# A change to a kernel

A Trainium2 kernel in Tile. Each change is traced through the code before it is run; then its result is given, and at the end why.

## The inputs

From the reference program:

~~~python
D_MODEL = 1024
BATCH = 1
SEQ = 256
DEPTH = 1
N_MEM = 256
EPS = 1e-6
MLSTM_HEADS = 4
MLSTM_HEAD_DIM = D_MODEL // MLSTM_HEADS
MLSTM_DIM = MLSTM_HEADS * MLSTM_HEAD_DIM
MLSTM_CHUNK = 128
CONV_WIDTH = 4
SGU_GROUPS = 8
SGU_GROUP_DIM = D_MODEL // SGU_GROUPS
SGU_DIM = SGU_GROUPS * SGU_GROUP_DIM
SGU_CHUNK = 128
N_BRANCH = 2
IN_WIDTHS = (2 * MLSTM_DIM, MLSTM_DIM, MLSTM_DIM, MLSTM_HEADS, MLSTM_HEADS, SGU_DIM, SGU_DIM, N_BRANCH * D_MODEL)
IN_DIM = sum(IN_WIDTHS)
SPLIT_POINTS = tuple(int(s) for s in np.cumsum(IN_WIDTHS)[:-1])
XATTN_HEADS = 4
XATTN_HEAD_DIM = D_MODEL // XATTN_HEADS
XATTN_DIM = XATTN_HEADS * XATTN_HEAD_DIM
MOE_GROUPS = 4
EXPERTS_PER_GROUP = 8
N_EXPERTS = MOE_GROUPS * EXPERTS_PER_GROUP
MOE_TOPK = 2
EXPERT_FF = D_MODEL // 2
MOE_BLOCK = 128
GRID_W = 64
CTX_LEN = 256
D_HYENA = 512
HYENA_ORDER = 2
FILTER_EMB = 33
FILTER_WIDTH = 64
FILTER_TARGET = 1e-2
FAST_DECAY_PCT = 0.3
SLOW_DECAY_PCT = 1.5
N_HEADS = 4
HEAD_DIM = 64
def setup_inputs(seed=0):
    out = dict(first_inputs(seed))
    for name, value in second_inputs(seed + 1).items():
        if name != "x":
            out[name + "_2"] = value
    return out
def setup_inputs(seed=0):
    import zlib
    import numpy as np
    out = dict(_drawn_inputs(seed))
    spreads = {}
    factors = {'norm_mix_g': 3.42,
     'b_gate': 8.0,
     'conv_b': 48.899,
     'mh_norm_g': 4.691,
     'sgu_norm_g': 5.064,
     'b_s': 4.104,
     'norm_x_g': 7.07,
     'norm_mem_g': 8.0,
     'b_rg': 64.0,
     'b_re': 37.744,
     'norm_f_g': 8.532,
     'b_ada_2': 3.325,
     'g_mix_post_2': 34.407,
     'g_ffn_pre_2': 2.725,
     'g_ffn_post_2': 36.074,
     'hy_conv_b_2': 28.69,
     'hy_f_b1_2': 18.183,
     'hy_f_b2_2': 19.125,
     'hy_f_b3_2': 4.639,
     'hy_f_freq_2': 25.343,
     'lambda_q1_2': 3.177,
     'lambda_k1_2': 170.824,
     'att_subln_g_2': 39.624,
     'norm_moe_g': 8.0,
     'w_rg': 3.051,
     'w_re': 3.004,
     'w1': 2.82,
     'g_mix_pre_2': 2.772,
     'hy_f_w1_2': 3.161,
     'hy_f_w2_2': 2.89,
     'hy_f_w3_2': 3.025,
     'lambda_q2_2': 8.0,
     'lambda_k2_2': 64.0}
    for name, (base, spread) in spreads.items():
        noise = np.random.default_rng([zlib.crc32(name.encode()), seed]).standard_normal(out[name].shape)
        drawn = base * np.exp(spread * noise) if base else spread * noise
        out[name] = __import__('jax').numpy.asarray(drawn.astype(out[name].dtype))
    for name, factor in factors.items():
        out[name] = (out[name] * factor).astype(out[name].dtype)
    return out
~~~

## The kernel

This version passes the check below. Parts that the changes do not touch are left out, as marked.

~~~python
import math
from contextlib import ExitStack
import numpy as np
import concourse.bass as bass
import concourse.tile as tile
from concourse import mybir
F32 = mybir.dt.float32
F32R = mybir.dt.float32r
BF16 = mybir.dt.bfloat16
I32 = mybir.dt.int32
AF = mybir.ActivationFunctionType
OP = mybir.AluOpType
AX = mybir.AxisListType
PSUM = bass.MemoryType.PSUM
P = 128
D = 1024
# ... lines 17 to 25 left out
WIDE = ("x", "mem", "w_in", "w_out", "w_xq", "w_xkv", "w_xo", "w1", "w3", "w2", "mh_norm_g", "sgu_norm_g", "b_gate", "b_if",
# ... lines 27 to 30 left out
def layout(inp):
# ... lines 32 to 36 left out
    g["l_wif"] = blocks(a["w_in"][0][:, 4096:4104])
    g["l_wr"] = blocks(np.concatenate([a["w_rg"][0], a["w_re"][0]], 1))
    g["l_br"] = np.concatenate([a["b_rg"][0], a["b_re"][0]])[None]
    g["l_wsT"] = a["w_s"][0].transpose(2, 0, 1)
# ... lines 41 to 79 left out
def body(nc, tc, I, out, dbg=None):
    with ExitStack() as ctx:
        _body(nc, tc, I, out, ctx, dbg or {})
def _body(nc, tc, I, out, ctx, dbg):
    V, A, G, T = nc.vector, nc.scalar, nc.gpsimd, nc.tensor
# ... lines 85 to 87 left out
    wk = ctx.enter_context(tc.tile_pool(name="wk", bufs=1))
    ps = ctx.enter_context(tc.tile_pool(name="ps", bufs=1, space=PSUM))
    def pool(name, side=None):
        kw = {"side": side} if side else {}
        return tc.tile_pool(name=name, bufs=1, reuse_waits="tile", **kw)
# ... lines 93 to 123 left out
    def wloads(wsrc, c0, n, KB=8):
        return [wload(wsrc[kb * P:(kb + min(4, KB - kb)) * P, c0:c0 + n], min(4, KB - kb), n) for kb in range(0, KB, 4)]
    def bcast(pl, src, n, off=0, eng=None, name=None, **kw):
        t = pl.tile([P, n], F32, name=name or "bc", **kw)
        (eng or nc.gpsimd).dma_start(t, bass.AP(tensor=src.tensor, offset=src.offset + off, ap=[[0, P], [1, n]]))
        return t
# ... lines 130 to 135 left out
    G.memset(nhalf, -0.5)
    w_in = I["w_in"][0]
    w_qk0 = [wtile(4, 512), wtile(4, 512)]
    def w_qk(k):
        return w_qk0[k // 4][:, k % 4:k % 4 + 2, :], w_in[k * P:(k + 2) * P, 0:512].rearrange("(k p) n -> p k n", p=P)
# ... lines 141 to 145 left out
    A.activation(wk.tile([P, 8], F32, name="warm", tag="rs8", bufs=4), nhalf, AF.Copy)
# ... lines 147 to 152 left out
    x = cst.tile([P, 2, D], F32, name="x")
# ... lines 154 to 159 left out
    bif = bcast(cst, I["b_if"], 8, name="bif")
    after, pend, last = [], [], {}
    def rsq(ss, k, mul, name="rs", pl=None):
# ... lines 163 to 166 left out
        G.tensor_scalar(r, ss, mul, EPS, op0=OP.mult, op1=OP.add)
        last["pool"] = G.tensor_tensor(r, r, nhalf[:, :k], op=OP.pow)
        return r
    def junk():
        return wk.tile([P, D], BF16, name="junk", tag="junk", bufs=1)
# ... lines 172 to 176 left out
    def hilo(hi, lo, src, sc=1.0):
        A.activation(hi, src, AF.Copy, scale=sc)
        V.scalar_tensor_tensor(lo, src, sc, f(hi), op0=OP.mult, op1=OP.subtract)
    def lo_of(lo, hi, src, g_, b):
        tb = wk.tile([P, S], F32, name="tb", tag="tb", bufs=1)[:, :lo.shape[1]]
        V.tensor_scalar(tb, src, g_, b, op0=OP.mult, op1=OP.add)
        V.tensor_tensor(lo, tb, f(hi), op=OP.subtract)
    def rows_of(dst, gcol):
        for hf in range(2):
            p = smp("rbc")
            for k in range(4):
                T.matmul(p[:, k * P:(k + 1) * P], gcol[:, 4 * hf + k:4 * hf + k + 1].to_broadcast([P, P]), ident,
# ... lines 189 to 196 left out
    def tr_split(src, KB, gcol=None, sc=1.0, bcol=None, hl=None, name="t", g="A"):
        hi, lo = hl if hl else (xTt(name + "h", g), xTt(name + "l", g))
        for kk in range(0, KB, 2):
# ... lines 200 to 203 left out
            for j in range(2):
# ... lines 205 to 207 left out
                else:
                    last["hi"] = A.activation(hi[:, k, :], pv[:, j, :], AF.Identity, bias=bcol[:, k:k + 1], scale=gcol[:, k:k + 1])
                    lo_of(lo[:, k, :], hi[:, k, :], pv[:, j, :], gcol[:, k:k + 1], bcol[:, k:k + 1])
        return hi, lo
    def split(w, n, place=None):
# ... lines 213 to 217 left out
        with tc.issue_after(last["sq"].ins) if "sq" in last else ExitStack():
            last["act"] = A.activation(h[:, :n], w, AF.Copy)
        last["dve"] = V.tensor_tensor(l[:, :n], w, f(h[:, :n]), op=OP.subtract)
        return h, l
    def dense(xh, xl, KB, ws, n, consume, ahead=None, tail=0):
        accs = [acc(), acc()]
        def products(k, t, h, l):
            s = slice(t * P, (t + 1) * P)
            p = accs[t][:, :n]
            T.matmul(p, xh[:, k, s], h[:, :n], start=k == 0, stop=False)
            T.matmul(p, xh[:, k, s], l[:, :n], start=False, stop=False)
            T.matmul(p, xl[:, k, s], h[:, :n], start=False, stop=k == KB - 1)
        held = []
        for k in range(KB):
            if ahead:
                ahead(k)
            held.append((k, split(ws[k // 4][:, k % 4, :], n)))
            if pend:
                pend.pop(0)()
            if k < KB - tail:
                for t in range(2):
                    products(k, t, *held[-1][1])
                held.pop()
            if k % 4 == 3 and after:
                after.pop(0)()
        for t in range(2):
            for k, hl in held:
                products(k, t, *hl)
            consume(t, accs[t][:, :n])
    def dense_T(xh, xl, KB, ws, n, consume, ahead=None):
        nb = n // P
        accs = [acc().rearrange("p (b s) -> p b s", b=2) for _ in range(0, nb, 2)]
        for k in range(KB):
            if ahead:
                ahead(k)
            h, l = split(ws[k // 4][:, k % 4, :], n)
            if pend:
                pend.pop(0)()
            for b in range(nb):
                s = slice(b * P, (b + 1) * P)
                p = accs[b // 2][:, b % 2, :]
                T.matmul(p, h[:, s], xh[:, k, :], start=k == 0 and b % 2 == 0, stop=False)
                T.matmul(p, h[:, s], xl[:, k, :], start=False, stop=False)
                T.matmul(p, l[:, s], xh[:, k, :], start=False, stop=k == KB - 1 and b in (nb - 1, b // 2 * 2 + 1))
            if k % 4 == 3 and after:
                after.pop(0)()
        for i, p in enumerate(accs):
            consume(i, p[:, :min(2, nb - 2 * i), :])
    def dense_tm(xh, xl, chunks, places, done=None):
        sp, i_ = [], 0
        for ws, n, _ in chunks:
            sp.append([])
            for k in range(8):
                sp[-1].append(split(ws[k // 4][:, k % 4, :], n, places[i_]))
                i_ += 1
        for t in range(2):
            s = slice(t * P, (t + 1) * P)
            for (ws, n, consume), hl in zip(chunks, sp):
                p = acc()[:, :n]
                for k, (h, l) in enumerate(hl):
                    T.matmul(p, xh[:, k, s], h[:, :n], start=k == 0, stop=False)
                    T.matmul(p, xh[:, k, s], l[:, :n], start=False, stop=False)
                    T.matmul(p, xl[:, k, s], h[:, :n], start=False, stop=k == 7)
                    if k % 4 == 3 and after:
                        after.pop(0)()
# ... lines 283 to 286 left out
        def place():
            return [pl.tile([P, 512], F32R, name=nm, tag=nm, bufs=bufs) for nm in ("sh", "sl")]
        return [place] * n
    def tr_t(src, t, hi, lo, gcol, bcol):
        s = slice(t * P, (t + 1) * P)
        for kk in (0, 4):
            p = tpp()
            for j in range(4):
                T.transpose(p[:, j * P:(j + 1) * P], src[:, (kk + j) * P:(kk + j + 1) * P], ident)
            for j in range(4):
                k = kk + j
                pj = p[:, j * P:(j + 1) * P]
                A.activation(hi[:, k, s], pj, AF.Identity, bias=bcol[:, k:k + 1], scale=gcol[:, k:k + 1])
                lo_of(lo[:, k, s], hi[:, k, s], pj, gcol[:, k:k + 1], bcol[:, k:k + 1])
    def copy_to(dst, **kw):
        def c(t, p):
            A.activation(dst[:, t, :], p, AF.Copy, **{k: v[:, t:t + 1] for k, v in kw.items()})
        return c
    mx = mixctx.enter_context(pool("mx"))
    def big(name, shape=(P, 2, D)):
        return mx.tile(list(shape), F32, name=name, tag="big", bufs=6)
    xh, xl = xTt("xmh", "A"), xTt("xml", "A")
    def x_hilo(k):
        hilo(xh[:, k, :], xl[:, k, :], xT0[:, k, :], col["norm_mix_g"][:, k:k + 1])
    for k in range(2):
        x_hilo(k)
    cbm = mx.tile([P, I["c_b"].shape[1]], F32, name="cbm")
    nc.sync.dma_start(cbm, I["c_b"])
    triu, maskT, maskN, sel127, nident = (cbm[:, k * P:(k + 1) * P] for k in range(5))
    rx = rsq(sumsq(x), 2, 1.0 / D, name="rx", pl=mx)
    rxh = mx.tile([P, 2], F32, name="rxh")
    V.tensor_scalar(rxh, rx, 0.5, None, op0=OP.mult)
    adac = cst.tile([P, 48, 2], F32, name="adac")
    mods = cst.tile([P, 7, 8], F32, name="mods")
    bada = col["b_ada_2"]
    def cond(pl, names):
        t = pl.tile([P, len(names), D], F32, name="cb")
        for i_, nm in enumerate(names):
            nc.gpsimd.dma_start(t[:, i_, :], bass.AP(tensor=I[nm].tensor, offset=I[nm].offset, ap=[[0, P], [1, D]]))
        return t
    def ada_steps(cb, n0, n1, k, tile_, ahead):
        w = {}
        ns = list(range(n0, n1, k))
        def load(i_):
            if i_ < len(ns):
                w[i_] = tile_()
                nc.gpsimd.dma_start(w[i_], I["l_waT"][ns[i_] * P:(ns[i_] + k) * P, :].rearrange("(k p) n -> p k n", p=P))
        def first():
            with tc.issue_after(last["act"].ins):
                A.activation(cb, cb, AF.Silu)
            with tc.issue_after(last["pool"].ins):
                for i_ in range(ahead):
                    load(i_)
        def step(i_):
            for b in range(k):
                n = ns[i_] + b
                for r_ in range(cb.shape[1]):
                    with tc.issue_after(last["dve"].ins):
                        V.scalar_tensor_tensor(junk(), w[i_][:, b, :], 1.0, cb[:, r_, :], op0=OP.mult, op1=OP.mult,
                                               accum_out=adac[:, n, r_:r_ + 1])
            load(i_ + ahead)
        return [first] + [lambda i_=i_: step(i_) for i_ in range(len(ns))]
    def make_mods():
        for r_ in range(2):
            V.tensor_tensor(adac[:, 0:16, r_], adac[:, 0:16, r_], bada[:, 0:16], op=OP.add)
            V.scalar_tensor_tensor(mods[:, r_, :], adac[:, 8:16, r_], 1.0, col["g_mix_pre_2"], op0=OP.add, op1=OP.mult)
            V.tensor_copy(mods[:, 5 + r_, :], adac[:, 0:8, r_])
    def make_mods2():
        V.tensor_tensor(adac[:, 16:40, 0], adac[:, 16:40, 0], bada[:, 16:40], op=OP.add)
        V.scalar_tensor_tensor(mods[:, 2, :], adac[:, 32:40, 0], 1.0, col["g_ffn_pre_2"], op0=OP.add, op1=OP.mult)
        V.tensor_tensor(mods[:, 3, :], adac[:, 16:24, 0], col["g_mix_post_2"], op=OP.mult)
    def make_mods3():
        V.tensor_tensor(adac[:, 40:48, 0], adac[:, 40:48, 0], bada[:, 40:48], op=OP.add)
        V.tensor_tensor(mods[:, 4, :], adac[:, 40:48, 0], col["g_ffn_post_2"], op=OP.mult)
    def none():
        pass
    with tc.issue_after(last["pool"].ins):
        cb = cond(mx, ("c_2", "c_ctx_2"))
    steps = ada_steps(cb, 0, 16, 1, lambda: wk.tile([P, 1, D], F32, name="waT", tag="xTB", bufs=2), 2)
    ada = [steps[0]] + [none] * 2
# ... lines 367 to 372 stand in the diff
        p = smp("row")
        for t in range(2):
            T.matmul(p[:, t * P:(t + 1) * P], src[:, t:t + 1].to_broadcast([P, P]), ident, start=True, stop=True)
        V.tensor_copy(dst, p[:, :S])
    def qk_chunk(ch):
        def c_qk(i_, p):
            if (ch, i_) == (0, 0):
                row_of(rxr, rx)
            qn = mx.tile([P, 2, S], F32, name="qn", tag="qn", bufs=2)
            def first():
                V.tensor_tensor(qn, p, rxr[:, None, :].to_broadcast([P, 2, S]), op=OP.mult)
            def conv(j):
                blk = ch * 4 + 2 * i_ + j
                pv = qn[:, j, :]
                y = mx.tile([P, S], F32, name="cy", tag="cy", bufs=3)
                A.activation(y, pv, AF.Identity, bias=cbc[:, blk:blk + 1], scale=cwc[:, 48 + blk:49 + blk])
                for tap_ in (2, 1, 0):
                    sh = 3 - tap_
                    V.scalar_tensor_tensor(y[:, sh:], pv[:, :S - sh], cwc[:, 16 * tap_ + blk:16 * tap_ + blk + 1],
                                           y[:, sh:], op0=OP.mult, op1=OP.add)
                A.activation((qT if blk < 8 else kT)[:, blk % 8, :], y, AF.Silu)
# ... lines 394 to 399 stand in the diff
    V.tensor_tensor(whl[:, :, 8:16], wif, f(whl[:, :, 0:8]), op=OP.subtract)
    def gate_logits():
        pz = smp("pz")
        for k in range(8):
            T.matmul(pz[0:16, :S], whl[:, k, :], xh[:, k, :], start=k == 0, stop=False)
            T.matmul(pz[0:8, :S], whl[:, k, 0:8], xl[:, k, :], start=False, stop=k == 7)
        zT = mx.tile([16, S], F32, name="zT")
        V.tensor_copy(zT, pz[0:16, :S])
        p = tpp()
        for t in range(2):
            T.transpose(p[:, 16 * t:16 * t + 16], zT[:, t * P:(t + 1) * P], ident[0:16, 0:16])
        pv = p[:, 0:32].rearrange("p (t n) -> p t n", t=2)
        zl = mx.tile([P, 2, 8], F32, name="zl")
        V.tensor_copy(zl, pv[:, :, 8:16])
        V.tensor_tensor(z, pv[:, :, 0:8], zl, op=OP.add)
        for t in range(2):
            V.scalar_tensor_tensor(z[:, t, :], z[:, t, :], rx[:, t:t + 1], bif, op0=OP.mult, op1=OP.add)
    qT, kT = big("qT", (P, 8, S)), big("kT", (P, 8, S))
    qk_chunk(0)
    gate_logits()
    zi, zf = z[:, :, 0:4], z[:, :, 4:8]
    sp = mx.tile([P, 2, 4], F32, name="sp")
    V.scalar_tensor_tensor(sp, zf, -1.0, zf, op0=OP.mult, op1=OP.max)
    A.activation(sp, sp, AF.Exp, scale=-1.0)
    A.activation(sp, sp, AF.Ln, bias=1.0)
    lf = mx.tile([P, 2, 4], F32, name="lf")
    V.scalar_tensor_tensor(lf, zf, 0.0, sp, op0=OP.min, op1=OP.subtract)
    pb = smp("pb")
    T.matmul(pb[:, :8], triu, lf.rearrange("p c h -> p (c h)"), start=True, stop=True)
    b_ = mx.tile([P, 2, 4], F32, name="b_")
    V.tensor_copy(b_.rearrange("p c h -> p (c h)"), pb[:, :8])
    a_ = mx.tile([P, 2, 4], F32, name="a_")
    V.tensor_tensor(a_, zi, b_, op=OP.subtract)
    cm = mx.tile([P, 2, 4], F32, name="cm")
    for c in range(2):
        pa = smp("pa")
        for h in range(4):
            T.matmul(pa[:, h * P:(h + 1) * P], a_[:, c, h:h + 1].to_broadcast([P, P]), ident, start=True, stop=True)
        am = mx.tile([P, 4, P], F32, name="am", tag="am", bufs=1)
        V.tensor_tensor(am, pa.rearrange("p (h s) -> p h s", h=4), maskN[:, None, :].to_broadcast([P, 4, P]), op=OP.add)
        V.tensor_reduce(cm[:, c, :], am, AX.X, OP.max)
    M_ = mx.tile([P, 2, 4], F32, name="M_")
    mt = mx.tile([P, 2, 4], F32, name="mt")
    V.tensor_scalar(M_[:, 0, :], cm[:, 0, :], 0.0, None, op0=OP.max)
    V.tensor_tensor(mt[:, 0, :], b_[:, 0, :], M_[:, 0, :], op=OP.add)
    pl_ = smp("pl")
    T.matmul(pl_[:, 0:4], sel127, M_[:, 0, :], start=True, stop=True)
    T.matmul(pl_[:, 4:8], sel127, mt[:, 0, :], start=True, stop=True)
    ml = mx.tile([P, 2, 4], F32, name="ml")
    V.tensor_copy(ml.rearrange("p c h -> p (c h)"), pl_[:, :8])
    V.tensor_tensor(M_[:, 1, :], cm[:, 1, :], ml[:, 1, :], op=OP.max)
    V.tensor_tensor(mt[:, 1, :], b_[:, 1, :], M_[:, 1, :], op=OP.add)
    ex = mx.tile([P, 2, 4], F32, name="ex")
    V.tensor_tensor(ex[:, 0, :], a_[:, 0, :], ml[:, 0, :], op=OP.subtract)
    V.tensor_tensor(ex[:, 1, :], ml[:, 1, :], M_[:, 1, :], op=OP.subtract)
    A.activation(ex, ex, AF.Exp)
    em = mx.tile([P, 2, 4], F32, name="em")
    A.activation(em, mt, AF.Exp, scale=-1.0)
    ws, iw = ex[:, 0, :], ex[:, 1, :]
    DT = []
    for c in range(2):
        pm = smp("pm")
        for h in range(4):
            T.matmul(pm[:, h * P:(h + 1) * P], M_[:, c, h:h + 1].to_broadcast([P, P]), nident, start=True, stop=True)
        dt = mx.tile([P, 4, P], F32, name="dt%d" % c)
        V.tensor_tensor(dt, pm.rearrange("p (h s) -> p h s", h=4), maskT[:, None, :].to_broadcast([P, 4, P]), op=OP.add)
        for h in range(4):
# ... lines 467 to 488 stand in the diff
        psd = smp("psd")
        s = slice(c * P, (c + 1) * P)
        for h in range(4):
            for db in range(2):
                T.matmul(psd[:, h * P:(h + 1) * P], kT[:, 2 * h + db, s], qT[:, 2 * h + db, s], start=db == 0, stop=db == 1)
        sd = mx.tile([P, 4, P], F32, name="sd%d" % c)
        V.scalar_tensor_tensor(sd, psd.rearrange("p (h s) -> p h s", h=4), 1.0 / 16, DT[c], op0=OP.mult, op1=OP.mult)
        SD.append(sd)
    for h in range(4):
        pk = tpp()
        for db in range(2):
            T.transpose(pk[:, db * P:(db + 1) * P], kT[:, 2 * h + db, 0:P], ident)
        kw = mx.tile([P, 256], F32, name="kw", tag="kw", bufs=2)
        V.tensor_scalar(kw, pk[:, :256], ws[:, h:h + 1], 1.0 / 16, op0=OP.mult, op1=OP.mult)
        C = mx.tile([P, 2, 257], F32, name="C", tag="C", bufs=2)
        for db in range(2):
            pc = smp("pc")
            T.matmul(pc[:, :257], kw[:, db * P:(db + 1) * P], vv[:, 0, h, :], start=True, stop=True)
            A.activation(C[:, db, :], pc[:, :257], AF.Copy)
        pn = smp("pn0")
        T.matmul(pn[:, :257], SD[0][:, h, :], vv[:, 0, h, :], start=True, stop=True)
        A.activation(num[:, 0, h, :], pn[:, :257], AF.Copy)
        pi = smp("pi")
        for db in range(2):
            T.matmul(pi[:, :257], qT[:, 2 * h + db, P:S], C[:, db, :], start=db == 0, stop=db == 1)
        it = mx.tile([P, 257], F32, name="it", tag="it", bufs=1)
        A.activation(it, pi[:, :257], AF.Copy, scale=iw[:, h:h + 1])
        pn = smp("pn1")
        T.matmul(pn[:, :257], SD[1][:, h, :], vv[:, 1, h, :], start=True, stop=True)
        V.tensor_tensor(num[:, 1, h, :], pn[:, :257], it, op=OP.add)
    dd = mx.tile([P, 8], F32, name="dd")
    den = num[:, :, :, 256:257].rearrange("p c h o -> p (c h o)")
    V.scalar_tensor_tensor(dd, den, -1.0, den, op0=OP.mult, op1=OP.max)
    V.tensor_tensor(dd, dd, em.rearrange("p c h -> p (c h)"), op=OP.max)
    V.reciprocal(dd, dd)
    hs = mx.tile([P, 8], F32, name="hs")
    for c in range(2):
        for h in range(4):
            q = 4 * c + h
            A.activation(junk()[:, :256], num[:, c, h, :256], AF.Square, scale=dd[:, q:q + 1], accum_out=hs[:, q:q + 1])
    r2 = rsq(hs, 8, 1.0 / 256)
    V.tensor_tensor(r2, r2, dd, op=OP.mult)
    vn, uu = big("vn"), big("uu")
    for base, dst in ((5128, vn), (4104, uu)):
        for ch in range(2):
            def c_g(t, p, ch=ch, dst=dst):
                A.activation(dst[:, t, ch * 512:(ch + 1) * 512], p, AF.Gelu_apprx_tanh, scale=rx[:, t:t + 1])
            dense(xh, xl, 8, wloads(w_in, base + ch * 512, 512), 512, c_g)
        if dst is vn:
            r = rsq(sumsq(vn), 2, 1.0 / D)
            for t in range(2):
                V.scalar_tensor_tensor(vn[:, t, :], vn[:, t, :], r[:, t:t + 1], sgg, op0=OP.mult, op1=OP.mult)
            ya = big("ya")
            for c in range(2):
                for h in range(4):
                    q = 4 * c + h
                    V.scalar_tensor_tensor(ya[:, c, h * 256:(h + 1) * 256], num[:, c, h, :256], r2[:, q:q + 1],
                                           mhg[:, h * 256:(h + 1) * 256], op0=OP.mult, op1=OP.mult)
    for g in range(8):
        p = smp("pmix")
        gs = slice(g * P, (g + 1) * P)
        pv = p[:, :256].rearrange("p (c d) -> p c d", c=2)
        T.matmul(pv, wsT[:, g, :], vn[:, :, gs], start=True, stop=True)
        V.scalar_tensor_tensor(uu[:, :, gs], pv, col["b_s"][:, g:g + 1], uu[:, :, gs], op0=OP.add, op1=OP.mult)
    for ch in range(2):
        def c_o(t, p, ch=ch):
            th = mx.tile([P, 512], F32, name="tho", tag="tho", bufs=2)
            A.activation(th, p, AF.Tanh, scale=rxh[:, t:t + 1])
            y = ya[:, t, ch * 512:(ch + 1) * 512]
            V.scalar_tensor_tensor(y, th, 1.0, y, op0=OP.add, op1=OP.mult)
        dense(xh, xl, 8, wloads(w_in, 3072 + ch * 512, 512), 512, c_o)
    for br, dst in ((1, uu), (0, ya)):
        bg = bcast(mx, I["b_gate"], D, off=br * D, tag="gbc", bufs=2)
        for ch in range(2):
            def c_gt(t, p, ch=ch, dst=dst, bg=bg, br=br):
                s = slice(ch * 512, (ch + 1) * 512)
                th = mx.tile([P, 512], F32, name="tho", tag="tho", bufs=2)
                V.scalar_tensor_tensor(th, p, rx[:, t:t + 1], bg[:, s], op0=OP.mult, op1=OP.add)
                A.activation(th, th, AF.Tanh, scale=0.5)
                V.scalar_tensor_tensor(dst[:, t, s], th, 1.0, dst[:, t, s], op0=OP.add, op1=OP.mult)
                if br == 0:
                    V.scalar_tensor_tensor(ya[:, t, s], uu[:, t, s], 2.0, ya[:, t, s], op0=OP.mult, op1=OP.add)
            dense(xh, xl, 8, wloads(w_in, 6152 + br * D + ch * 512, 512), 512, c_gt)
    while after:
        after.pop(0)()
    yh, yl = tr_split(ya, 8, sc=0.25, name="y", g="B")
    mixctx.close()
    kvctx = ExitStack()
    pp2 = kvctx.enter_context(pool("pp2", "right"))
    kTc, vc = pp2.tile([P, 4, S], F32, name="kTc"), pp2.tile([P, 2, 512], F32, name="vc")
    wbctx = ExitStack()
    NB = 9
    wpB = wbctx.enter_context(tc.tile_pool(name="wpB", bufs=NB, side="right", reuse_waits="tile"))
    set_ring([wpA] * NA + [wpB] * NB)
    xactx = ExitStack()
    xa = xactx.enter_context(pool("xa"))
    def b8(name, shape=(P, 8, S)):
        return xa.tile(list(shape), F32, name=name, tag="b8", bufs=3)
    def add_x(ch):
        def c(t, p):
            xs = x[:, t, ch * 512:(ch + 1) * 512]
            V.tensor_tensor(xs, p, xs, op=OP.add)
        return c
    def to_T(dst, nat):
        for kk in (0, 2):
            V.tensor_copy(dst[:, kk:kk + 2, :], tr4(nat, kk))
    def xnat(name):
        return xa.tile([P, 2, 512], F32, name=name, tag="nat", bufs=1)
    later = {}
    for nm, chs in (("w_out", (0, 1)), ("w_xkv", (0,)), ("w_xq", (0, 1)), ("w_xkv", (1, 2, 3))):
        for ch in chs:
            later[nm, ch] = lambda nm=nm, ch=ch: wloads(I[nm][0], ch * 512, 512)
    order = [("w_out", 0), ("w_out", 1), ("w_xkv", 0), ("w_xq", 0), ("w_xq", 1), ("w_xkv", 1), ("w_xkv", 2), ("w_xkv", 3)]
    W = {k: later[k]() for k in order[:2]}
    memT, memn = b8("memT"), b8("memn", (P, 2, D))
    nc.sync.dma_start(memT, I["l_memT"].rearrange("p (k s) -> p k s", k=8))
    nc.sync.dma_start(memn, I["mem"][0].rearrange("(t p) d -> p t d", p=P))
    W.update({k: later[k]() for k in order[2:]})
    for ch in range(2):
        dense(yh, yl, 8, W["w_out", ch], 512, add_x(ch), tail=4 * ch)
    mh, ml_ = xTt("memh", "A"), xTt("meml", "A")
    with tc.issue_after(last["dve"].ins):
        for k in range(8):
            hilo(mh[:, k, :], ml_[:, k, :], memT[:, k, :], col["norm_mem_g"][:, k:k + 1])
    rm = rsq(sumsq(memn), 2, 1.0 / D, name="rm", pl=xa)
    kTx, vx, qTx = b8("kTx"), b8("vx", (P, 2, D)), b8("qTx")
    tap("x1", x)
    rx1 = rsq(sumsq(x), 2, 1.0 / D, name="rx1", pl=xa)
    sc1 = xa.tile([P, 2, 2], F32, name="sc1")
    for i_, c_ in enumerate((-1.0 / 16, 1.0 / 16)):
        G.tensor_scalar(sc1[:, i_, :], rx1, c_, None, op0=OP.mult)
    xh, xl = tr_split(x, 8, col["norm_x_g"], name="xx", g="B")
    def keys(ch):
        nat = xnat("knat")
        dense(mh, ml_, 8, W["w_xkv", ch], 512, copy_to(nat, scale=rm))
        to_T(kTx[:, 4 * ch:4 * ch + 4, :], nat)
    def queries(ch):
        def c_xq(i_, p):
            A.activation(qTx[:, 4 * ch + 2 * i_:4 * ch + 2 * i_ + 2, :], p, AF.Copy)
        dense_T(xh, xl, 8, W["w_xq", ch], 512, c_xq)
    def softmax(ch):
        for h in (2 * ch, 2 * ch + 1):
# ... lines 631 to 640 left out
            for t in range(2):
                pe = xa.tile([P, S], F32, name="pe", tag="pe", bufs=2)
                A.activation(pe, pv[:, t, :], AF.Exp, bias=mxx[:, 0, t:t + 1], scale=sc1[:, 1, t:t + 1],
# ... lines 644 to 657 left out
    wxo = [wloads(I["w_xo"][0], ch * 512, 512) for ch in range(2)]
    wck = [wloads(I["w_in_2"][0], 2048 + ch * 512, 512) for ch in range(2)]
    for ch in range(2, 4):
        dense(mh, ml_, 8, W["w_xkv", ch], 512, copy_to(vx[:, :, (ch - 2) * 512:(ch - 1) * 512], scale=rm))
# ... lines 662 to 669 left out
    cx = b8("cx", (P, 2, D))
    for t in range(2):
        nc.gpsimd.dma_start(cx[:, t, :], I["ctx_2"][0, t * P:(t + 1) * P, :])
    rc = rsq(sumsq(cx), 2, 1.0 / D)
# ... lines 674 to 676 left out
    for ch in range(2):
        dense(oh, ol, 8, wxo[ch], 512, add_x(ch))
# ... lines 679 to 684 left out
    brt = bcast(mo, I["l_br"], 36, name="brt")
# ... lines 686 to 694 left out
    for kk in range(0, 8, 2):
        pv = tr4(x, kk)
        A.activation(xmT[:, kk, :], pv[:, 0, :], AF.Copy, scale=g_moe[:, kk:kk + 1])
        V.tensor_scalar(xmT[:, kk + 1, :], pv[:, 1, :], g_moe[:, kk + 1:kk + 2], None, op0=OP.mult)
    rxm = rsq(sumsq(x), 2, 1.0 / D, name="rxm", pl=mo)
# ... lines 700 to 703 left out
    xnh, xnl = (xTt(n, "A", F32R, (P, 2, D)) for n in ("xnh", "xnl"))
    for t in range(2):
        A.activation(xnh[:, t, :], x[:, t, :], AF.Copy, scale=rxm[:, t:t + 1])
# ... lines 707 to 712 left out
    def first_max(src, dst, desc, shape, name):
# ... lines 714 to 716 left out
        return m, [
            lambda: V.tensor_reduce(m, src, AX.X, OP.max),
            lambda: V.tensor_tensor(dst, src, m[tuple(ax)].to_broadcast([P] + shape), op=OP.is_equal),
            lambda: V.tensor_tensor(dst, dst, desc, op=OP.mult),
            lambda: V.tensor_reduce(w, dst, AX.X, OP.max),
            lambda: V.tensor_tensor(dst, dst, w[tuple(ax)].to_broadcast([P] + shape), op=OP.is_equal)]
# ... lines 723 to 729 left out
    d8 = desc32[:, None, None, 0:8].to_broadcast([P, 2, 4, 8])
    gmx, s0 = first_max(gl, goh, desc4[:, None, :].to_broadcast([P, 2, 4]), [2, 4], "fg")
# ... lines 732 to 739 left out
    gb4 = goh[:, :, :, None].to_broadcast([P, 2, 4, 8])
    for k in range(2):
        V.tensor_tensor(E4[k], E4[k], gb4, op=OP.mult)
# ... lines 743 to 751 left out
    with tc.issue_after(chain.ins):
# ... lines 753 to 756 left out
    V.tensor_tensor(sl, pv, ebase[:, None, :].to_broadcast([P, 2, 32]), op=OP.add)
    V.tensor_scalar(far, pv, float(CAP), 1e6, op0=OP.is_ge, op1=OP.mult)
    V.tensor_tensor(sl, sl, far, op=OP.add)
# ... lines 760 to 762 left out
    V.tensor_tensor(tm, Ef, sl[:, None, :, :].to_broadcast([P, 2, 2, 32]), op=OP.mult)
    V.tensor_reduce(dest, tm, AX.X, OP.add)
    pre_ = mo.tile([P, 3, 32], F32, name="pre")
    def gather(iot, d1, d2, xg):
# ... lines 767 to 770 left out
        for k in range(8):
# ... lines 772 to 775 left out
            A.activation(xg[:, k, :], p[:, :256], AF.Copy, scale=g_moe[:, k:k + 1])
# ... lines 777 to 784 left out
    def ctx_k():
        def c_kc(i_, p):
            A.activation(kTc[:, 2 * i_:2 * i_ + 2, :], p, AF.Copy)
        dense_T(ch_, cl_, 8, wck[0], 512, c_kc)
    def ctx_v():
        dense(ch_, cl_, 8, wck[1], 512, copy_to(vc))
# ... lines 791 to 794 left out
    V.tensor_tensor(ge, gl, gmx[:, :, None].to_broadcast([P, 2, 4]), op=OP.subtract)
# ... lines 796 to 802 left out
        V.tensor_tensor(m, m, goh, op=OP.mult)
# ... lines 804 to 808 left out
    V.tensor_scalar(den2, ee, 1.0, None, op0=OP.add)
# ... lines 810 to 813 left out
    def bc_rows(dst, src):
        p = smp("prow")
        for k in range(2):
            for t in range(2):
                T.matmul(p[:, k * S + t * P:k * S + (t + 1) * P], src[:, k, t:t + 1].to_broadcast([P, P]), ident,
# ... lines 819 to 849 left out
    def overflow(n_over):
        with tc.If(n_over > 0):
# ... lines 852 to 861 left out
            V.tensor_tensor(lsf, ordn[0:1, None, :].to_broadcast([1, 8, 32]),
                            iota[0:1, 0:8, None].to_broadcast([1, 8, 32]), op=OP.is_equal)
            oe = op_.tile([1, 32], F32, name="oe")
            V.tensor_tensor(oe, ov[0:1, :], iota[0:1, 0:32], op=OP.mult)
            V.tensor_tensor(lsf, lsf, oe[:, None, :].to_broadcast([1, 8, 32]), op=OP.mult)
# ... lines 867 to 873 left out
            for k, e in enumerate(Ek):
                V.tensor_tensor(tm_, e, ordn[:, None, :].to_broadcast([P, 2, 32]), op=OP.mult)
# ... lines 876 to 886 left out
            with tc.For_i(0, n_over, 1):
# ... lines 888 to 903 left out
                for st in range(2):
# ... lines 905 to 909 left out
                    for q in range(2):
                        A.activation(ohT[q][:, :, st * P:(st + 1) * P],
                                     p[:, 2 * q * P:2 * (q + 1) * P].rearrange("p (q s) -> p q s", q=2), AF.Copy)
# ... lines 913 to 941 left out
    def filters():
# ... lines 943 to 973 left out
        def inverse():
            for ri in range(2):
# ... lines 976 to 979 left out
                A.activation(dft[:, 2 + ri], p.rearrange("p (b s) -> p b s", b=2), AF.Copy, scale=(1 - 2 * ri) / 256.0)
# ... lines 981 to 1005 left out
        def fH(n, ri):
            src = st["src"][ri]
            for fb_ in range(2):
# ... lines 1009 to 1011 left out
                if ri == 0:
                    for k in range(4):
                        T.matmul(p[:, k * P:(k + 1) * P], col["hy_bias_2"][:, 4 * n + k:4 * n + k + 1].to_broadcast([P, P]),
                                 ident, start=False, stop=k == 3)
                A.activation(Hf[:, n, ri, fb_, :], p, AF.Copy)
# ... lines 1017 to 1019 left out
    def wide_ring():
        late["fctx"].close()
        wc = late["wc"]
        late["nfg"] = wc.enter_context(pool("nfg", "right")).tile([P, D], F32, name="nfg")
# ... lines 1024 to 1026 left out
    def norm_part(t, hf, xs):
        if not (t or hf):
            late["xr"] = xTt("xr", "A", F32, (P, 2, D))
# ... lines 1030 to 1036 left out
        for i_, v in enumerate((x, late["xr"])):
            v, d = (v[:, 0, :], late["sq0"][:, i_:i_ + 1]) if t == 0 else (v[:, 1, s], late["sq"][:, i_, hf:hf + 1])
            last["sq"] = A.activation(junk()[:, :v.shape[1]], v, AF.Square, accum_out=d)
    hooks = {3: lambdas, 4: filters, 13: wide_ring}
    for j in range(NE // 2):
# ... lines 1042 to 1060 left out
        V.tensor_tensor(sg, sg, hp[1], op=OP.mult)
# ... lines 1062 to 1065 left out
        A.activation(hT, p.rearrange("p (q s) -> p q s", q=4), AF.Copy)
# ... lines 1067 to 1092 left out
    r2 = wk.tile([P, 2], F32, name="r2", tag="rs2", bufs=4)
    V.tensor_scalar(r2, s12[:, :, 0], EPS / D, EPS * EPS, op0=OP.mult, op1=OP.add)
    V.scalar_tensor_tensor(r2, s12[:, :, 1], 1.0 / D, r2, op0=OP.mult, op1=OP.add)
    r2pow = G.tensor_tensor(r2, r2, nhalf[:, :2], op=OP.pow)
    with tc.issue_after(r2pow.ins):
        r1 = rsq(s12[:, :, 0], 2, 1.0 / D)
    xs2 = xTt("xs2", "A", F32, (P, 2, D))
    for t in range(2):
        V.tensor_scalar(xs2[:, t, :], xr[:, t, :], r2[:, t:t + 1], None, op0=OP.mult)
    xh, xl = tr_split(xs2, 8, mods[:, 0, :], bcol=mods[:, 5, :], name="x2", g="B")
    with tc.issue_after(last["hi"].ins):
        for t in range(2):
            A.activation(x[:, t, :], xr[:, t, :], AF.Copy, scale=r1[:, t:t + 1])
# ... lines 1106 to 1113 left out
    steps = ada_steps(cb2, 16, 40, 1, lambda: hy.tile([P, 1, D], F32, name="waT", tag="waT", bufs=2), 2)
    after.extend(steps + [make_mods2])
    parts = hy.tile([P, 12, S], F32, name="parts", tag="parts", bufs=1)
    hcw, hcb = col["hy_conv_w_2"], col["hy_conv_b_2"]
    for ch in range(3):
        def c_h(i_, p, ch=ch):
            for j in range(2):
                b = ch * 4 + 2 * i_ + j
                pv, y = p[:, j, :], parts[:, b, :]
                A.activation(y, pv, AF.Identity, bias=hcb[:, b:b + 1], scale=hcw[:, 12 + b:13 + b])
                V.scalar_tensor_tensor(y[:, 1:], pv[:, :S - 1], hcw[:, b:b + 1], y[:, 1:], op0=OP.mult, op1=OP.add)
                V.scalar_tensor_tensor(y[:, :S - 1], pv[:, 1:], hcw[:, 24 + b:25 + b], y[:, :S - 1], op0=OP.mult, op1=OP.add)
        dense_T(xh, xl, 8, wloads(w_in2, ch * 512, 512), 512, c_h)
    z2h = z2l = None
    zt = parts[:, 0:4, :]
    for n in range(2):
        zn = u4("zn")
        for t in range(2):
# ... lines 1132 to 1134 left out
            A.activation(zn[:, t, :], p, AF.Copy)
# ... lines 1136 to 1168 left out
    for ch in range(2):
        nat = hy.tile([P, 2, 512], F32, name="qk2", tag="nat", bufs=2)
        dense(xh, xl, 8, wloads(w_in2, 1536 + ch * 512, 512), 512, copy_to(nat))
        rt = u4("rt")
        for t in range(2):
# ... lines 1174 to 1176 left out
            for x_ in range(2):
                V.tensor_tensor(r4[:, :, :, x_, :], q4[:, :, :, 1 - x_, :], s4[:, None, :, x_, :].to_broadcast([P, 8, 2, 16]), op=OP.mult)
            qv = nat[:, t, :].rearrange("p (h c) -> p h c", h=8)
            V.tensor_tensor(qv, qv, rope[:, 0, t, None, :].to_broadcast([P, 8, 64]), op=OP.mult)
            V.tensor_tensor(nat[:, t, :], nat[:, t, :], rt[:, t, :], op=OP.add)
        for kk in (0, 2):
            p = tr4(nat, kk)
            A.activation((qT2, kTn)[ch][:, kk:kk + 2, :], p, AF.Copy)
    aT6 = hy.tile([P, 6, 4, P], F32, name="aT6", tag="parts", bufs=1)
    aTs = [aT6[:, i_] for i_ in range(6)] + [hy.tile([P, 4, P], F32, name="aT%d" % i_) for i_ in range(2)]
    def softmaxes(t, h):
# ... lines 1188 to 1194 left out
        for i_ in range(2):
            V.tensor_reduce(st[:, i_, 0:1], ps_[i_], AX.X, OP.max)
            V.tensor_scalar(st[:, i_, 0:1], st[:, i_, 0:1], -0.125, None, op0=OP.mult)
            A.activation(pe[:, i_, :], ps_[i_], AF.Exp, bias=st[:, i_, 0:1], scale=0.125, accum_out=st[:, i_, 1:2])
# ... lines 1199 to 1205 left out
        A.activation(aTs[4 * t + h], p.rearrange("p (m s) -> p m s", m=4), AF.Copy)
    for t in range(2):
        for h in range(4):
            softmaxes(t, h)
        if after:
            after.pop(0)()
    dense(xh, xl, 8, wloads(w_in2, 2560, 512), 512, copy_to(vn2))
    gts = [xTt("gts%d" % br, "A", F32) for br in range(2)]
    def gate(br, ch):
        def c_g2(i_, p):
            A.activation(gts[br][:, 4 * ch + 2 * i_:4 * ch + 2 * i_ + 2, :], p, AF.Tanh, scale=0.5)
        dense_T(xh, xl, 8, wloads(w_in2, 3072 + br * D + ch * 512, 512), 512, c_g2)
# ... lines 1218 to 1221 left out
    for t in range(2):
# ... lines 1223 to 1228 left out
        for h in range(4):
            A.activation(junk()[:, :P], oo[:, t, h * P:(h + 1) * P], AF.Square, scale=2.0 ** -40,
# ... lines 1231 to 1235 left out
    V.tensor_tensor(r, r, om, op=OP.mult)
# ... lines 1237 to 1241 left out
    V.tensor_scalar(sub4, col["att_subln_g_2"].to_broadcast([P, 4]), 1.0 - 0.2, None, op0=OP.mult)
# ... lines 1243 to 1246 left out
    for br, (bh, bl, wn) in enumerate(((z2h, z2l, "w_hy_up_2"), (oh, ol, "w_att_up_2"))):
        for ch in range(2):
# ... lines 1249 to 1255 left out
            dense_T(bh, bl, 4, wloads(I[wn][0], ch * 512, 512, KB=4), 512, c_up2)
    while after:
        after.pop(0)()
# ... lines 1259 to 1264 left out
    def post(gcol):
        gb = tp2.tile([P, D], F32, name="gb", tag="bc", bufs=1)
        rows_of(gb, gcol)
        ys = [tp2.tile([P, D], F32, name="py", tag="py", bufs=2) for t in range(2)]
# ... lines 1269 to 1275 left out
        def add(t, n=D):
            s2 = wk.tile([P, 1], F32, name="s2", tag="ss", bufs=4)
            V.tensor_tensor(s2, ss[:, t, 0:1], ss[:, t, 1:2], op=OP.add)
            r = rsq(s2, 1, 1.0 / D)
            for s in (slice(c, c + n) for c in range(0, D, n)):
# ... lines 1281 to 1284 left out
    xh, xl = xTt("xfh", "A"), xTt("xfl", "A")
    def ffn_in(t):
# ... lines 1287 to 1289 left out
        r = rsq(ss, 1, 1.0 / D)
        V.tensor_scalar(ys[t], x[:, t, :], r, None, op0=OP.mult)
        tr_t(ys[t], t, xh, xl, mods[:, 2, :], adac[:, 24:32, 0])
    spctx = ExitStack()
    sp = spctx.enter_context(pool("sp"))
    dense_tm(mh2, ml2, [(wloads(I["w_out_2"][0], ch * 512, 512), 512, use(ch)) for ch in range(2)],
# ... lines 1296 to 1300 left out
    after += [none] * 3
    for st_ in ada_steps(cb3, 40, 48, 1, lambda: ff.tile([P, 1, D], F32, name="waT", tag="waT", bufs=1), 1):
        after += [st_, none]
    after.append(make_mods3)
# ... lines 1305 to 1307 left out
    for c0 in range(0, DFF, 512):
# ... lines 1309 to 1314 left out
        wg, wu = wloads(I["w_ffn_gate_2"][0], c0, n), wloads(I["w_ffn_up_2"][0], c0, n)
        if c0 == 0:
            dense_tm(xh, xl, [(wg, n, c_sg), (wu, n, c_up)], [None] * 4 + in_pool(ff, 10, 10) + [None] * 2)
# ... lines 1318 to 1329 left out
        dense_T(xh, xl, 8, wg, n, c_sgT)
        dense_T(xh, xl, 8, wu, n, c_upT)
    while after:
        after.pop(0)()
    use, add, ys = post(mods[:, 4, :])
    for ch in range(2):
        dense(fh, fl, NK, wloads(I["w_ffn_down_2"][0], ch * 512, 512, KB=NK), 512, use(ch), tail=4 * ch)
# ... lines 1337 to 1340 left out
_INS = ["x", "mem", "norm_mix_g", "w_in", "b_gate", "b_if", "conv_w", "conv_b", "mh_norm_g", "sgu_norm_g", "w_s", "b_s",
# ... lines 1342 to 1347 left out
def kernel(**inputs):
# ... lines 1349 to 1355 left out
    out = nc.dram_tensor("out_0_dram", (1, S, D), F32, kind="ExternalOutput").ap()
# ... lines 1357 to 1360 left out
~~~

## The check

Each version is built for the chip and then run in the instruction-level simulator with its race detector on. The run must end, and the outputs must be finite and agree with the reference within bounds. A version can fail by a data race, a semaphore race, a deadlock, NaN or inf, wrong values, a read of memory that it has not written, or a refusal by the build. The simulator fills memory that was never written with NaN and refuses most reads of bytes that still belong to an earlier tile. Tile gives a tile its slot at its first write; tiles of one tag take their slots in the order in which the code first writes them, while other ready work may be reordered; a deadlock over slots is found when the kernel is built.

## Change 1, to the kernel above

~~~diff
--- before.py
+++ after.py
@@ -367,6 +367,7 @@
     for i_ in range(1, 17, 2):
         ada += [steps[i_], steps[i_ + 1], none]
     ada.append(make_mods)
+    after += [none] * 5 + ada[:1] + ada[2:]
     cwc, cbc = col["conv_w"], col["conv_b"]
     rxr = mx.tile([P, S], F32, name="rxr")
     def row_of(dst, src):
@@ -394,6 +395,13 @@
             pend.extend([lambda: (first(), conv(0)), lambda: conv(1)])
         dense_T(xh, xl, 8, wloads(w_in, ch * 512, 512) if ch else w_qk0, 512, c_qk,
                 None if ch else lambda k: k < 6 and x_hilo(k + 2))
+    vv = big("vv", (P, 2, 4, 257))
+    G.memset(vv[:, :, :, 256:257], 1.0)
+    def v_chunk(ch):
+        def c_v(t, p):
+            A.activation(vv[:, t, 2 * ch:2 * ch + 2, 0:256], p.rearrange("p (h d) -> p h d", h=2), AF.Copy,
+                         scale=rx[:, t:t + 1])
+        dense(xh, xl, 8, wloads(w_in, 2048 + ch * 512, 512), 512, c_v)
     z = mx.tile([P, 2, 8], F32, name="z")
     whl = mx.tile([P, 8, 16], F32R, name="whl")
     A.activation(whl[:, :, 0:8], wif, AF.Copy)
@@ -467,22 +475,16 @@
             A.activation(dt[:, h, :], dt[:, h, :], AF.Exp, bias=a_[:, c, h:h + 1])
         DT.append(dt)
     qk_chunk(1)
+    v_chunk(0)
     wsT = mx.tile([P, 8, P], F32, name="wsT")
     with tc.issue_after(last["pool"].ins):
         mhg = bcast(mx, I["mh_norm_g"], D, tag="gbc", bufs=2)
         sgg = bcast(mx, I["sgu_norm_g"], D, tag="gbc", bufs=2)
         nc.gpsimd.dma_start(wsT, I["l_wsT"])
         last["pool"] = G.tensor_tensor(wsT, wsT, triu[:, None, :].to_broadcast([P, 8, P]), op=OP.mult)
-    for ch in range(2, 4):
-        qk_chunk(ch)
-    after += ada
-    vv = big("vv", (P, 2, 4, 257))
-    G.memset(vv[:, :, :, 256:257], 1.0)
-    for ch in range(2):
-        def c_v(t, p, ch=ch):
-            A.activation(vv[:, t, 2 * ch:2 * ch + 2, 0:256], p.rearrange("p (h d) -> p h d", h=2), AF.Copy,
-                         scale=rx[:, t:t + 1])
-        dense(xh, xl, 8, wloads(w_in, 2048 + ch * 512, 512), 512, c_v)
+    qk_chunk(2)
+    v_chunk(1)
+    qk_chunk(3)
     num = big("num", (P, 2, 4, 257))
     SD = []
     for c in range(2):
~~~

### Trace

1. Diff, in order.
   - Hunk 1: `after += [none] * 5 + ada[:1] + ada[2:]` now runs before any `qk_chunk`. It touches the list `after`, tile `cb`, tag "xTB" (2 slots) and `adac`.
   - Hunk 2: `vv = big(...)`, its memset and `v_chunk(ch)` move up before `z`. It touches tag "big" (6 slots).
   - Hunk 3: the order after `DT` becomes qk 1, v 0, the `wsT` loads, qk 2, v 1, qk 3, then `num`. The old `after += ada` and the V loop go. It touches `acc()` banks, `pend`, `qT`, `kT` and the weight ring.

2. Hunk 1, count. `ada` holds 3 entries, then 8 triples, then `make_mods`: 28. Without index 1 it is 27, and 5 fillers make 32. Each 8-block dense pops at k=3 and k=7. Four qk, two v, four for `vn`/`uu`, two `c_o` and four gate calls are 16 calls, so 32 pops. All run before `while after`, which would drain any remainder.

3. Hunk 1, early closures: are their names set? The pops go 2 in qk 0, 2 in qk 1, and in v 0 a filler at k=3 and `first` at k=7. `first` reads `last["act"]`, set in `split`, and `last["pool"]`, set by `rsq` for `rx`. `cb` was loaded by `cond(mx, ...)` earlier in the code. The first `step` comes after the filler `ada[2]`, in qk 2 at k=7, after `load(0)` and `load(1)` were emitted. `load(i_ + ahead)` follows step `i_`, so each reuse of the two waT slots stands after its reader. Whether `xT0` shares "xTB" is in left-out lines; its last `x_hilo` read, for block 7, is emitted in qk 0 at k=5, before `first`. No fault follows here.

4. Hunk 2: does the "big" order still fit six slots? The first writes are now `vv` (memset), `qT`, `kT`, `num`, `vn`, `ya`, `uu`. The seventh, `uu`, needs one release; `vv` is last read by the "pn1" matmuls, emitted before `uu`. The shape (P,2,4,257) was already in the tag, so the slot size holds. The memset is on GpSimd into SBUF, which is legal, and column 256 is disjoint from c_v's `0:256`.

5. Hunk 2, operands: `rx` precedes `v_chunk`; `xh`/`xl` are complete after qk 0, since `ahead` reaches `x_hilo(7)` at k=5. The ScalarE read of the accumulator with a [P,1] scale is the old instruction.

6. Hunk 3, `pend`. `c_qk` does not write `qT`/`kT` itself. It runs `pend.extend([lambda: (first(), conv(0)), lambda: conv(1)])`, and only `conv` has `A.activation((qT if blk < 8 else kT)[:, blk % 8, :], y, AF.Silu)`. Each qk call therefore leaves four closures, and `if pend: pend.pop(0)()` in the next `dense`/`dense_T` runs one per k.
   - qk 0 leaves 4; qk 1 pops them at k=0..3.
   - qk 1 leaves 4 at its end; v 0 pops them at k=0..3, writing `qT` blocks 4 to 7.
   - qk 2 starts with `pend` empty and leaves 4; v 1 pops them, writing blk 8..11, which is `kT[:, 0:4]`.
   - qk 3 starts empty and leaves 4, for blk 12..15, which is `kT[:, 4:8]`.

7. Who pops the last four before `kT` is read? After `qk_chunk(3)` the printed lines run `num = big(...)`, `SD = []`, `for c in range(2):`, `psd = smp("psd")` and the matmuls directly. None calls `pend.pop`. The next popping call is the `dense` for `vn`, after the whole head loop. In the old order the two V dense calls stood between `qk_chunk(3)` and this loop, and the first of them drained the list; that drain left with the block.

8. First trips of the read: c=0, h=0 reads `kT[:, 0]` and `kT[:, 1]`, h=1 reads `kT[:, 2:4]`, all written. h=2, db=0 reads `kT[:, 4, 0:P]`, block 12, with no earlier write in the code. Tile draws dependencies from accesses already traced, so no edge can make this matmul follow a write traced later. The transposes `T.transpose(pk..., kT[:, 2 * h + db, 0:P], ident)` repeat the read for h=2 and 3. The bytes of `kT[:, 4:8]` are unwritten by this tile.

9. Remaining place: accumulators. Chunk 3's banks stay live until `vn`'s dense pops them. That call writes two more accumulators at k=0 while the old pair waits, the same four-live pattern as qk 1 over qk 0; `psd` and the others use `smp` or `tpp`. The slot count of `acc` is left out. The late conv writes are traced before `uu`'s first write, so they need not block it.

10. Weighing: the slot order, the hook count and the early `ada` steps close. The undrained `pend` after `qk_chunk(3)` is certain on every schedule: the score matmul for h=2 takes half of `kT` that no instruction has filled. The forecast is a read of unwritten memory, met before any NaN could reach an output.

Verdict before the run: it reads memory that it has not written, or goes out of bounds (chance of passing: 3 in 100).

### Result

The version read memory that it had not written, or went out of bounds.

~~~text
RuntimeError: Attempt to read data for sbuf tensor kT_125 (id: 32) accessed memory that's uninitialized
~~~

## Trying a fix

Step 7 found it: `kT_125` is the `kT` tile whose blocks 4 to 7 await chunk 3's four closures. A repair must empty `pend` between `qk_chunk(3)` and the score loop; draining there keeps the new order of the V chunks.

~~~diff
--- before.py
+++ after.py
@@ -486,4 +486,6 @@
     v_chunk(1)
     qk_chunk(3)
+    while pend:
+        pend.pop(0)()
     num = big("num", (P, 2, 4, 257))
     SD = []
~~~

The drain traces blocks 12 to 15 before any score matmul or transpose, so every read of `kT` has an earlier write to wait for. It adds no tile: two `qn` slots hold chunk 3's pair, `cy` turns over as before, and both accumulators are released earlier. The hook count stays 32 and the order of "big" holds. What remains is a second fault around the early `ada` loads, whose "xTB" neighbours are in left-out lines. Chance of passing: 88 in 100.

The patched version passed the check.

The pass bears out the missing drain, and no second fault showed around the early `ada` loads. The patched version was not run on a chip. The patch cures the fault, because the writes of the four closures are traced before the first score matmul. It gives up their interleaving with a `dense`, and `pend` is empty when the one for `vn` starts. Putting `v_chunk(1)` after `qk_chunk(3)` would also drain the list. The pass does not show whether `xT0` shares "xTB".

## Why change 1 failed

The rule that decides the case is this: Tile orders accesses already traced, so a write held in a closure exists for Tile only once the closure has been popped and called. No edge can put it before a read that is traced earlier. Before the change, the first `dense` of the V loop protected the score loop, since it stood after `for ch in range(2, 4):` and popped the list.

On a chip (not run) the matmuls and transposes for heads 2 and 3 would use stale bytes of the slot in the failing version, so it would be harmed too.

The trace in hindsight. The forecast was right. Steps 6 to 8 decided it. The counts of 28, 27 and 32 hooks and of 16 calls hold when recounted.

Step 9 is false in "while the old pair waits": `pend.pop(0)()` at k=0 stands before the products, so the first `first()` has already read one old accumulator in code order, and one old one waits, until k=2. For the same reason "the same four-live pattern" is false: in code order three are live at k=0, in qk 1 over qk 0 as well. Step 10 is false in "takes half of `kT`": the score matmuls for h=2 read blocks 4 and 5, a quarter of it, and heads 2 and 3 together read the half. Neither slip changes the verdict.

Step 9 also rests on the left-out slot count of `acc`, and step 3 leaves open whether `xT0` shares "xTB"; the result settles neither. The patched version keeps the early hooks and the order of "big", so its pass fits what steps 2 to 4 say of them.

To carry over. When a call that queues its writes, the code that drains the queue, or a read of the queued writes is moved or removed, check that each queued write is still run before the first read of its bytes, whether by a later call or by a plain loop.
